# A change to a kernel

A Trainium2 kernel in Tile for eight cores. Each change is traced through the code before it is run; then its result is given, and at the end why.

## The inputs

From the reference program:

~~~python
D_MODEL = 2048
BATCH = 1
SEQ = 256
DEPTH = 1
CHUNK = 64
EPS = 1e-6
PLE_DIM = 256
POOL_WINDOWS = (2, 4, 8, 16)
POOL_WIDTH = D_MODEL // 2
POOL_GROUP_DIM = POOL_WIDTH // len(POOL_WINDOWS)
SGU_BLOCK = 128
SGU_GROUPS = 8
SGU_WIDTH = D_MODEL // 2
SGU_GROUP_DIM = SGU_WIDTH // SGU_GROUPS
N_IN = POOL_WIDTH + 2 * SGU_WIDTH
N_EXPERT_GROUPS = 4
EXPERTS_PER_GROUP = 8
N_EXPERTS = N_EXPERT_GROUPS * EXPERTS_PER_GROUP
TOP_K_EXPERT = 2
D_EXPERT = D_MODEL // 4
MOE_BLOCK_ROWS = 256
kernel_name = "hybrid_pool_sgu_hmoe_block"
~~~

The reference program's inputs, by name, type and shape, before any split over the cores:

~~~text
x: bfloat16 [1, 256, 2048]
p: bfloat16 [1, 1, 256, 256]
g_mix: bfloat16 [1, 2048]
w_in: bfloat16 [1, 2048, 3072]
w_pool: bfloat16 [1, 4, 256, 256]
pool_scale: bfloat16 [1, 1024]
w_branch_a: bfloat16 [1, 1024, 2048]
sgu_ln_g: bfloat16 [1, 1024]
sgu_ln_b: bfloat16 [1, 1024]
w_spatial: bfloat16 [1, 8, 128, 128]
b_spatial: bfloat16 [1, 8, 128]
w_branch_b: bfloat16 [1, 1024, 2048]
w_merge_gate: bfloat16 [1, 2048, 4096]
b_merge_gate: bfloat16 [1, 4096]
w_out: bfloat16 [1, 2048, 2048]
g_ffn: bfloat16 [1, 2048]
w_router_group: bfloat16 [1, 2048, 4]
b_router_group: bfloat16 [1, 4]
w_router_expert: bfloat16 [1, 4, 2048, 8]
b_router_expert: bfloat16 [1, 4, 8]
w_exp_gate: bfloat16 [1, 32, 2048, 512]
w_exp_up: bfloat16 [1, 32, 2048, 512]
w_exp_down: bfloat16 [1, 32, 512, 2048]
g_ple: bfloat16 [1, 2048]
w_ple_gate: bfloat16 [1, 2048, 2048]
b_ple_gate: bfloat16 [1, 2048]
w_ple_up: bfloat16 [1, 256, 2048]
g_final: bfloat16 [2048]
~~~

## The kernel

This version passes the check below. Parts that the changes do not touch are left out, as marked.

~~~python
import numpy as np
import concourse.bass as bass
from concourse import mybir
from concourse.masks import make_identity
BF = mybir.dt.bfloat16
FH = mybir.dt.float16
F32 = mybir.dt.float32
U32 = mybir.dt.uint32
ACT = mybir.ActivationFunctionType
OP = mybir.AluOpType
AX = mybir.AxisListType
ALL = ("core_a", "core_b", "hbm")
GROUPS = [list(range(8))]
D = 2048
EPS = 1e-6
SQD = float(D) ** 0.5
CAP = 64
def input_shard_spec():
    return {
        "w_branch_a": (None, None, ALL),
        "w_branch_b": (None, None, ALL),
        "w_out": (None, ALL, None),
        "w_ple_gate": (None, None, ALL),
        "w_ple_up": (None, None, ALL),
        "b_ple_gate": (None, ALL),
        "g_final": (ALL,),
        "sgu_ln_g": (None, ALL),
        "sgu_ln_b": (None, ALL),
        "w_spatial": (None, ALL, None, None),
        "b_spatial": (None, ALL, None),
        "w_router_group": (None, ALL, None),
        "w_router_expert": (None, None, ALL, None),
        "w_exp_gate": (None, ALL, None, None),
        "w_exp_up": (None, ALL, None, None),
        "w_exp_down": (None, ALL, None, None),
    }
def _pool_tables():
    t = np.zeros((4, 256, 256), np.float32)
    for g, w in enumerate((2, 4, 8, 16)):
        for i in range(256):
            lo = max(0, i - w + 1)
            t[g, lo : i + 1, i] = 1.0 / min(i + 1, w)
            t[g, i, i] -= 1.0
    return t
def kernel(tc, ins, outs):
    nc = tc.nc
# ... lines 47 to 59 left out
    ):
        def ps(name, dt=F32):
            return psp.tile([128, 512 if dt == F32 else 1024], dt, name=name, tag="ps")
        mhalf = sb.tile([128, 2], F32, name="mhalf")
        nc.vector.memset(mhalf[:], -0.5)
        def rsqrt(dst, src, eps):
            w = dst.shape[1]
            nc.vector.tensor_scalar(dst, src, eps, None, OP.add)
            nc.gpsimd.tensor_tensor(dst, dst, mhalf[:, 0:w], OP.pow)
        pss = ps2.tile([128, 512], F32, name="pss")[:, 0:32]
        pz = [ps2.tile([128, 512], F32, name=f"pz{i}")[:, 0:256] for i in range(2)]
        def warm(n, after):
            for _ in range(n):
                nc.tensor.matmul(pz[0], lhsT=after[:, 0:128], rhs=after, start=True, stop=True)
        stA = sb.tile([128, 8, 4], F32, name="stA")
        agp = sb.tile([128, 8, 256], FH, name="agp", tag="c4", bufs=2)
        ags = sb.tile([128, 8, 256], FH, name="ags", tag="c4", bufs=2)
        awr = sb.tile([128, 8, 72], BF, name="awr")
        ax1 = sb.tile([128, 2, D], FH, name="ax1", tag="c8", bufs=2)
        agx = sb.tile([128, 8, 512], BF, name="agx", tag="c8", bufs=2)
        art = sb.tile([128, 2, 6], F32, name="art")
        front = tc.collective(
            replica_groups=GROUPS,
            shared_outs=[stA[:], agp[:], ags[:], awr[:], ax1[:], agx[:], art[:]],
            sems=7,
        )
        cc = front.__enter__()
        def gather(dst, src, sem, pat="R p f -> S p R f", **kw):
            inc = cc.remote_dma_broadcast_einops(dst, src, remote_sem=cc.sems[sem], repeat=pat, **kw)
            cc.wait_inc(cc.sems[sem], inc, acquire=[dst])
        def exchange(dst, src, sem, pat, **kw):
            inc = cc.remote_dma_broadcast_einops(dst, src, remote_sem=cc.sems[sem], rearrange=pat, **kw)
            cc.wait_inc(cc.sems[sem], inc, acquire=[dst])
        from concourse.mybir import DependencyClass, DependencyInfo, DependencyReason
        paced = []
        INFLIGHT = 4
        def load(dst, src, pace=True):
            d = nc.sync.dma_start(out=dst, in_=src)
            if pace:
                if len(paced) >= INFLIGHT:
                    tc.add_manual_dep(
                        d.ins,
                        paced[-INFLIGHT].ins.name,
                        DependencyInfo(DependencyClass.Sync, DependencyReason.DATA),
                        reason="bounded number of bulk loads in flight",
                    )
                paced.append(d)
            return d
        RING = 11
        def ring(name):
            return wp.tile([128, 16, 256], BF, name=name, tag="ring", bufs=RING)
        def pieces(dst, src, axis=1):
            n = dst.shape[axis] // 4
            for z in range(4):
                load(dst[:, z * n : z * n + n], src[:, z * n : z * n + n])
        rows = lambda ap: ap.rearrange("(r p) -> r p", p=128)
        vec = sb.tile([40, 128], BF, name="vec")
        nc.vector.memset(vec[:], 0.0)
        vg = sb.tile([32, 128], BF, name="vg")
        wsp = sb.tile([128, 128], BF, name="wsp")
# ... lines 120 to 124 left out
            (wsp[:], ins["w_spatial"][0, 0]),
        ):
            nc.scalar.dma_start(out=a, in_=b)
        xt = sb.tile([128, 2, D], BF, name="xt", tag="act8", bufs=3)
        for i in range(2):
            load(xt[:, i, :], ins["x"][0, i * 128 : (i + 1) * 128, :], pace=(i == 1))
        win = ins["w_in"][0].rearrange("(j p) n -> p j n", p=128)
        wva = ring("wva")
        wu_in = ring("wu_in")
        load(wva[:, :, 0:128], win[:, :, bass.ds(pid_s * 128 + 2048, 128)], pace=False)
        load(wva[:, :, 128:256], win[:, :, bass.ds(pid_s * 128, 128)], pace=False)
        load(wu_in[:, :, 0:128], win[:, :, bass.ds(pid_s * 128 + 1024, 128)], pace=False)
        paced.append(paced[-1])
        bt = sb.tile([128, 2, 256], FH, name="bt")
        xr = sb.tile([128, 512], BF, name="xr", tag="t1", bufs=4)
        wr = sb.tile([128, 2, 36], BF, name="wr")
        pt = sb.tile([128, 2, 256], BF, name="pt", tag="t1", bufs=4)
        wpu = sb.tile([128, 2, 256], BF, name="wpu", tag="t1", bufs=4)
        perm4 = sb.tile([128, 4], F32, name="perm4")
# ... lines 144 to 174 left out
        ]
        def some(n):
            for _ in range(min(n, len(small))):
                load(*small.pop(0), pace=False)
# ... lines 179 to 188 left out
        wpl = sb.tile([128, 8, 256], BF, name="wpl")
        wab = ring("wab")
        wba, wbb = wab[:, 0:8, :], wab[:, 8:16, :]
        for dst, src in (
            (wpl[:], ins["w_pool"][0].rearrange("g (i p) n -> p (g i) n", p=128)),
            (wba, ins["w_branch_a"][0].rearrange("(k p) n -> p k n", p=128)),
            (wbb, ins["w_branch_b"][0].rearrange("(k p) n -> p k n", p=128)),
        ):
            for z in range(2):
                load(dst[:, z * 4 : z * 4 + 4], src[:, z * 4 : z * 4 + 4])
                some(1)
        wo = ring("wo")[:].rearrange("p a b -> p (a b)").rearrange("p (k n) -> p k n", n=D)
        for k in range(2):
            for z in range(2):
# ... lines 203 to 207 left out
        some(9)
        wgd, wud, wdd = ins["w_exp_gate"][0], ins["w_exp_up"][0], ins["w_exp_down"][0]
        gu = [[[None] * 2 for _ in range(2)] for _ in range(4)]
        for q in range(2):
            for kh in range(2):
                for w, src in ((0, wgd), (1, wud)):
                    for e in (2 * q, 2 * q + 1):
                        t = ring(f"gu{e}{w}{kh}")[:].rearrange("p a b -> p (a b)").rearrange("p (k n) -> p k n", n=512)
                        pieces(t, src[e, kh * 1024 : kh * 1024 + 1024].rearrange("(j p) n -> p j n", p=128))
                        gu[e][w][kh] = t
        wdn = []
        for n in range(4):
            pair = []
            for q in range(2):
                t = ring(f"d{n}{q}")[:].rearrange("p a b -> p (a b)").rearrange("p (h k n) -> p h k n", h=2, n=512)
                for hh in range(2):
                    for z in range(2):
                        load(
                            t[:, hh, z * 2 : z * 2 + 2],
                            wdd[2 * q + hh].rearrange("(j p) n -> p j n", p=128)[
                                :, z * 2 : z * 2 + 2, n * 512 : (n + 1) * 512
                            ],
                        )
                pair.append(t)
            wdn.append(pair)
        wpg = ring("wpg")
        pieces(wpg, ins["w_ple_gate"][0].rearrange("(k p) n -> p k n", p=128))
        junkg = sb.tile([128, 2], F32, name="junkg")
        nc.scalar.activation(junkg[:], mhalf[:], ACT.Gelu_apprx_tanh)
        identf = sb.tile([128, 128], F32, name="identf")
        make_identity(nc, identf[:])
        ident = sb.tile([128, 128], BF, name="ident")
        nc.vector.tensor_copy(ident[:], identf[:])
        ones = sb.tile([128, 128], BF, name="ones")
        nc.vector.memset(ones[:], 1.0)
        onesf = sb.tile([128, 128], F32, name="onesf")
        nc.vector.memset(onesf[:], 1.0)
        ustr = sb.tile([128, 128], BF, name="ustr")
        nc.gpsimd.affine_select(
            out=ustr[:], in_=ones[:], compare_op=OP.is_gt, fill=0.0, base=0, pattern=[[1, 128]], channel_multiplier=-1
        )
        self32 = sb.tile([128, 2, 32], F32, name="self32")
        nc.vector.memset(self32[:], 0.0)
        sel = sb.tile([128, 2, 32], BF, name="sel")
        t32 = sb.tile([128, 32], F32, name="t32")
        for a in range(2):
            nc.vector.tensor_reduce(
                self32[:, a, a * 16 : a * 16 + 16], identf[:].rearrange("q (r p) -> q p r", p=16), AX.X, OP.add
            )
        nc.vector.tensor_copy(sel[:], self32[:])
        nc.vector.tensor_reduce(t32[:], identf[:].rearrange("q (j t) -> q t j", t=32), AX.X, OP.add)
        io64i = sb.tile([128, CAP], mybir.dt.int32, name="io64i")
        nc.gpsimd.iota(io64i[:], pattern=[[1, CAP]], base=0, channel_multiplier=0)
        io64 = sb.tile([128, CAP], F32, name="io64")
        nc.vector.tensor_copy(io64[:], io64i[:])
        iogi = sb.tile([128, 4, 8], mybir.dt.int32, name="iogi")
        nc.gpsimd.iota(iogi[:], pattern=[[1, 4], [0, 8]], base=0, channel_multiplier=0)
        iog = sb.tile([128, 32], F32, name="iog")
        nc.vector.tensor_copy(iog[:], iogi[:].rearrange("p a b -> p (a b)"))
        pgm = ps("pgm", BF)
        nc.tensor.transpose(pgm[:, 0:16], vec[0:16, :], ident[0:16, 0:16])
        gmixT = sb.tile([128, 16], F32, name="gmixT")
        nc.vector.tensor_scalar(gmixT[:], pgm[:, 0:16], SQD, None, OP.mult)
        hT = sb.tile([128, 16, 256], FH, name="hT", tag="act8", bufs=3)
        for jj in range(4):
            pT = ps("pT", BF)
            for j4 in range(4):
                j = jj * 4 + j4
                for i in range(2):
                    nc.tensor.transpose(
                        pT[:, j4 * 256 + i * 128 : j4 * 256 + i * 128 + 128], xt[:, i, j * 128 : (j + 1) * 128], ident[:]
                    )
            for j4 in range(4):
                j = jj * 4 + j4
                if j4 % 2:
                    nc.scalar.activation(
                        hT[:, j, :], pT[:, j4 * 256 : j4 * 256 + 256], ACT.Copy, scale=gmixT[:, j : j + 1]
                    )
                else:
                    nc.vector.tensor_scalar(
                        hT[:, j, :], pT[:, j4 * 256 : j4 * 256 + 256], gmixT[:, j : j + 1], None, OP.mult
                    )
        ssx = sb.tile([128, 2], F32, name="ssx")
        junk = sb.tile([128, 2, D], BF, name="junk", tag="act8", bufs=3)
        nc.scalar.activation(junk[:, 0, :], xt[:, 0, :], ACT.Square, accum_out=ssx[:, 0:1])
        nc.vector.scalar_tensor_tensor(
            junk[:, 1, :], xt[:, 1, :], 1.0, xt[:, 1, :], OP.mult, OP.mult, accum_out=ssx[:, 1:2]
        )
        rsx = sb.tile([128, 2], F32, name="rsx")
        rsqrt(rsx[:], ssx[:], D * EPS)
        warm(18, hT[:, 8, :])
        gv = sb.tile([128, 2, 128], F32, name="gv", tag="j1", bufs=2)
        st = sb.tile([128, 2, 2], F32, name="st")
        asb = sb.tile([128, 2, 128], FH, name="asb")
        junk3 = sb.tile([128, 128], F32, name="junk3")
        for i in range(2):
            pva = ps("pva")
            for k in range(16):
                nc.tensor.matmul(
                    pva[:, 0:256], lhsT=hT[:, k, i * 128 : (i + 1) * 128], rhs=wva[:, k, :], start=(k == 0), stop=(k == 15)
                )
            nc.scalar.activation(
                gv[:, i, :], pva[:, 0:128], ACT.Gelu_apprx_tanh, scale=rsx[:, i : i + 1], accum_out=st[:, i, 0:1]
            )
            nc.vector.tensor_scalar(asb[:, i, :], pva[:, 128:256], rsx[:, i : i + 1], None, OP.mult)
            nc.vector.scalar_tensor_tensor(
                junk3[:], gv[:, i, :], 1.0, gv[:, i, :], OP.mult, OP.mult, accum_out=st[:, i, 1:2]
            )
        gather(stA[:], st[:].rearrange("p a b -> p (a b)"), 0)
        prx = ps("prx")
        dg = sb.tile([128, 2, 128], F32, name="dg", tag="j1", bufs=2)
# ... lines 319 to 321 left out
        rxb = sb.tile([128, 256], F32, name="rxb")
        nc.vector.tensor_copy(rxb[:], prx[:, 0:256])
        pvec = ps("pvec", BF)
        nc.tensor.transpose(pvec[:, 0:40], vec[:], ident[0:40, 0:40])
        vt = sb.tile([128, 40], F32, name="vt")
        nc.vector.tensor_copy(vt[:], pvec[:, 0:40])
        lngT, lnbT = vt[:, 16:17], vt[:, 17:18]
        pscT = lambda k: vt[:, 18 + k : 19 + k]
        bmgh = sb.tile([128, 4], F32, name="bmgh")
        nc.vector.tensor_scalar(bmgh[:], vt[:, 36:40], 0.5, None, OP.mult)
        def row_bcast(dst, r):
            nc.tensor.matmul(
                dst, lhsT=ident[0:40, r : r + 1].to_broadcast([40, 128]), rhs=vec[:], start=True, stop=True
            )
# ... lines 336 to 338 left out
        wsT = sb.tile([128, 128], BF, name="wsT")
# ... lines 340 to 343 left out
        bsb = sb.tile([128, 128], F32, name="bsb")
        nc.vector.tensor_copy(bsb[:], pbb[:, 128:256])
        BB = sb.tile([128, 128], F32, name="BB")
# ... lines 347 to 350 left out
        poolT = sb.tile([128, 256], FH, name="poolT")
# ... lines 352 to 356 left out
        uT = sb.tile([128, 256], F32, name="uT")
        nc.vector.tensor_tensor(uT[:], pu[:, 0:256], rxb[:], OP.mult)
        nc.scalar.activation(uT[:], uT[:], ACT.Gelu_apprx_tanh)
        stS = sb.tile([128, 4], F32, name="stS")
        nc.vector.tensor_reduce(stS[:], stA[:].rearrange("p r f -> p f r"), AX.X, OP.add)
        mus = sb.tile([128, 2, 2], F32, name="mus")
        nc.vector.tensor_scalar(mus[:], stS[:].rearrange("p (i s) -> p i s", s=2), 1.0 / 1024, None, OP.mult)
        var = sb.tile([128, 2], F32, name="var")
# ... lines 365 to 367 left out
        rsv = sb.tile([128, 2], F32, name="rsv")
        rsqrt(rsv[:], var[:], EPS)
        vn = sb.tile([128, 2, 128], FH, name="vn")
# ... lines 371 to 374 left out
        sg1 = sb.tile([128, 256], F32, name="sg1", tag="j1", bufs=2)
        sguT = sb.tile([128, 256], FH, name="sguT")
        for i in range(2):
            sl = slice(i * 128, (i + 1) * 128)
            nc.vector.scalar_tensor_tensor(sg1[:, sl], pvm[:, sl], lngT, BB[:], OP.mult, OP.add)
        nc.vector.tensor_tensor(sguT[:], sg1[:], uT[:], OP.mult)
        gather(ags[:], sguT[:], 2)
        gather(awr[:], wr[:].rearrange("p a b -> p (a b)"), 3)
        gt = sb.tile([128, 4, 256], FH, name="gt")
        for q in range(4):
            pg = ps("pg")
            for k in range(16):
                nc.tensor.matmul(
                    pg[:, 0:256],
                    lhsT=wmg[q // 2][:, k, (q % 2) * 128 : (q % 2) * 128 + 128],
                    rhs=hT[:, k, :],
                    start=(k == 0),
                    stop=(k == 15),
                )
            zg = sb.tile([128, 256], F32, name="zg", tag="j1", bufs=2)
            nc.vector.tensor_tensor(zg[:], pg[:, 0:256], rxb[:], OP.mult)
            nc.scalar.activation(gt[:, q, :], zg[:], ACT.Tanh, bias=bmgh[:, q : q + 1], scale=0.5)
        ypT = sb.tile([128, 8, 256], FH, name="ypT", tag="act8", bufs=3)
        for g in range(4):
            pyp = ps("pyp")
            for m in range(2):
# ... lines 401 to 408 left out
            for m in range(2):
                nc.vector.tensor_scalar(
                    ypT[:, g * 2 + m, :], pyp[:, m * 256 : (m + 1) * 256], pscT(g * 2 + m), None, OP.mult
                )
        mt = sb.tile([128, 2, 2, 128], FH, name="mt", tag="t1", bufs=4)
        ta = sb.tile([128, 2, 256], F32, name="ta", tag="f2", bufs=3)
        tb = sb.tile([128, 2, 256], F32, name="tb", tag="f2", bufs=3)
        for (w, src, t, q0) in ((wba, ypT, ta, 0), (wbb, ags, tb, 2)):
            py = ps("py")
            for m in range(2):
                for k in range(8):
                    nc.tensor.matmul(
                        py[:, m * 256 : (m + 1) * 256],
                        lhsT=w[:, k, m * 128 : (m + 1) * 128],
                        rhs=src[:, k, :],
                        start=(k == 0),
                        stop=(k == 7),
                    )
            nc.vector.scalar_tensor_tensor(
# ... lines 428 to 430 left out
                py[:],
                OP.add,
                OP.mult,
            )
        for m in range(2):
            nc.vector.tensor_tensor(
                mt[:, m].rearrange("p a (s t) -> p s a t", s=8),
                ta[:, m, :].rearrange("p (s a t) -> p s a t", s=8, a=2),
                tb[:, m, :].rearrange("p (s a t) -> p s a t", s=8, a=2),
                OP.add,
            )
        part = sb.tile([128, 2, D], FH, name="part", tag="act8", bufs=3)
        for a in range(2):
            for n in range(4):
                pw = ps("pw")
# ... lines 446 to 453 left out
                if n % 2:
                    nc.scalar.copy(part[:, a, n * 512 : (n + 1) * 512], pw[:])
                else:
                    nc.vector.tensor_copy(part[:, a, n * 512 : (n + 1) * 512], pw[:])
        exchange(
            ax1[:].rearrange("p a n -> p (a n)"),
            part[:].rearrange("p a n -> p (a n)"),
            4,
            "R (S p) f -> S (R p) f",
        )
        rb = sb.tile([128, 640], F32, name="rb")
        for lo, rws in ((0, (30, 31)), (256, (32, 33, 35))):
            prb = ps("prb")
            for x_, r in enumerate(rws):
                row_bcast(prb[:, x_ * 128 : x_ * 128 + 128], r)
            nc.vector.tensor_scalar(
                rb[:, lo : lo + 128 * len(rws)], prb[:, 0 : 128 * len(rws)], 1.0 if lo else SQD, None, OP.mult
            )
        gfinb, bpleb, rbias = rb[:, 0:256], rb[:, 256:512], rb[:, 512:548]
        pgv = ps("pgv", BF)
        nc.tensor.transpose(pgv[:, 0:32], vg[:], ident[0:32, 0:32])
        gT = sb.tile([128, 32], F32, name="gT")
        nc.vector.tensor_scalar(gT[:], pgv[:, 0:32], SQD, None, OP.mult)
        gffnT, gpleT = gT[:, 0:16], gT[:, 16:32]
        spread = sb.tile([16, 4, 4, 32], BF, name="spread")
# ... lines 479 to 491 left out
        gffnb = sb.tile([128, 512], F32, name="gffnb")
        nc.vector.tensor_scalar(gffnb[:], pgb[:], SQD, None, OP.mult)
        wrg = sb.tile([128, 16, 36], F32, name="wrg")
# ... lines 495 to 506 left out
        pTs = sb.tile([128, 2, 256], BF, name="pTs", tag="t1", bufs=4)
# ... lines 508 to 518 left out
        pup = sb.tile([128, 512], F32, name="pup")
# ... lines 520 to 530 left out
        x1 = sb.tile([128, 512], F32, name="x1")
        nc.vector.scalar_tensor_tensor(x1[:], px1[:], 0.5, xr[:], OP.mult, OP.add)
        xg = sb.tile([128, 512], BF, name="xg", tag="t1", bufs=4)
        nc.vector.tensor_tensor(xg[:], x1[:], gffnb[:], OP.mult)
        gather(agx[:], xg[:], 5, "R (q p) f -> S (R p) q f", sizes={"q": 8})
        ssp = sb.tile([128, 1], F32, name="ssp")
        junk4 = sb.tile([128, 512], F32, name="junk4", tag="f2", bufs=3)
# ... lines 538 to 540 left out
        x1T = sb.tile([128, 16, 32], F32, name="x1T")
# ... lines 542 to 549 left out
        rt = sb.tile([32, 6], F32, name="rt")
# ... lines 551 to 554 left out
        lgt = sb.tile([32, 40], F32, name="lgt")
        nc.vector.memset(lgt[:], -1e30)
        gm = sb.tile([32, 8], F32, name="gm")
        gi = sb.tile([32, 8], U32, name="gi")
        gif = sb.tile([32, 1], F32, name="gif")
        ngm = sb.tile([32, 1], F32, name="ngm")
        gs = sb.tile([32, 1], F32, name="gs")
        pen = sb.tile([32, 32], F32, name="pen")
        em = sb.tile([32, 8], F32, name="em")
        ei = sb.tile([32, 8], U32, name="ei")
        junk5 = sb.tile([32, 4], F32, name="junk5")
        ed = sb.tile([32, 1], F32, name="ed")
# ... lines 567 to 582 left out
        nc.vector.tensor_tensor(rt[:, 4:5], rt[:, 3:4], ed[:], OP.mult)
        gather(art[:], rt[:], 6, "R (a p) f -> S (R p) a f", sizes={"a": 2})
        front.__exit__(None, None, None)
        rsh, eif, wts = art[:, :, 0], art[:, :, 1:3], art[:, :, 3:5]
        m12 = sb.tile([128, 2, 2, 4], F32, name="m12")
# ... lines 588 to 590 left out
        msel = sb.tile([128, 2, 4], BF, name="msel")
        nc.vector.tensor_tensor(msel[:], m12[:, :, 0, :], m12[:, :, 1, :], OP.add)
        ppos = ps("ppos")
        nc.tensor.matmul(ppos[:, 0:4], lhsT=ustr[:], rhs=msel[:, 0, :], start=True, stop=True)
        nc.tensor.matmul(ppos[:, 4:8], lhsT=ones[:], rhs=msel[:, 0, :], start=True, stop=False)
        nc.tensor.matmul(ppos[:, 4:8], lhsT=ustr[:], rhs=msel[:, 1, :], start=False, stop=True)
        pos = sb.tile([128, 2, 4], F32, name="pos")
        nc.vector.tensor_copy(pos[:].rearrange("p a b -> p (a b)"), ppos[:, 0:8])
        mrs = sb.tile([128, 2, 4], F32, name="mrs")
        wsel = sb.tile([128, 2, 4], F32, name="wsel")
        for i in range(2):
            nc.vector.tensor_scalar(mrs[:, i, :], msel[:, i, :], art[:, i, 0:1], None, OP.mult)
            nc.vector.tensor_scalar(wsel[:, i, :], m12[:, i, 0, :], wts[:, i, 0:1], None, OP.mult)
            nc.vector.scalar_tensor_tensor(
                wsel[:, i, :], m12[:, i, 1, :], wts[:, i, 1:2], wsel[:, i, :], OP.mult, OP.add
            )
        P = sb.tile([128, 2, 4 * CAP], BF, name="P")
        W = sb.tile([128, 2, 4 * CAP], BF, name="W")
# ... lines 609 to 611 left out
                    nc.vector.tensor_scalar(
                        t[:, i, e * CAP : (e + 1) * CAP], io64[:], pos[:, i, e : e + 1], v[:, i, e : e + 1], OP.is_equal, OP.mult
                    )
        XT = sb.tile([128, 16, 256], BF, name="XT", tag="act8", bufs=3)
        for r in range(8):
            pX = ps("pX")
            for m in range(2):
                j, c = divmod(2 * r + m, 4)
                for i in range(2):
# ... lines 621 to 626 left out
                    )
            dst = XT[:, 2 * r : 2 * r + 2, :].rearrange("p a b -> p (a b)")
            if r % 2:
                nc.scalar.copy(dst, pX[:])
            else:
                nc.vector.tensor_copy(dst, pX[:])
        a2a = [
            sb.tile([128, 2, 8, 128], BF, name=f"a2a{z}", tag="c4", bufs=2) for z in range(2)
        ]
        ag2 = sb.tile([128, 4, 8, 128], BF, name="ag2", tag="c8", bufs=2)
        ssA = sb.tile([128, 8, 32], F32, name="ssA")
        ax2 = sb.tile([128, 8, 64], F32, name="ax2")
        ag3 = sb.tile([128, 2, 8, 129], U32, name="ag3", tag="c8", bufs=2)
        tail = tc.collective(
            replica_groups=GROUPS,
            shared_outs=[a2a[0][:], a2a[1][:], ag2[:], ssA[:], ax2[:], ag3[:]],
            sems=12,
        )
        cc = tail.__enter__()
        pS = ps("pS", BF)
        for q in range(2):
            for i in range(2):
                nc.tensor.transpose(
                    pS[:, q * 256 + i * 128 : q * 256 + i * 128 + 128], W[:, i, q * 128 : (q + 1) * 128], ident[:]
                )
        S = sb.tile([128, 2, 256], BF, name="S")
# ... lines 653 to 657 left out
        hid = sb.tile([128, 2, 512], BF, name="hid")
        hidT = sb.tile([128, 2, 4, 128], BF, name="hidT")
        sil = sb.tile([128, 512], F32, name="sil", tag="f2", bufs=3)
        for q in range(2):
            pgt, put = ps("pgt"), ps("put")
            for kh, w, pt_ in ((0, 0, pgt), (0, 1, put), (1, 0, pgt), (1, 1, put)):
                for k in range(kh * 8, kh * 8 + 8):
                    for hh in range(2):
                        e = 2 * q + hh
                        nc.tensor.matmul(
                            pt_[64 * hh : 64 * hh + 64, :],
                            lhsT=XT[:, k, e * CAP : (e + 1) * CAP],
                            rhs=gu[e][w][k // 8][:, k % 8, :],
                            start=(k == 0),
# ... lines 672 to 676 left out
            for j in range(4):
                nc.tensor.transpose(phT[:, j * 128 : (j + 1) * 128], hid[:, q, j * 128 : (j + 1) * 128], ident[:])
            nc.vector.tensor_copy(hidT[:, q].rearrange("p a b -> p (a b)"), phT[:, 0:512])
        x2T = sb.tile([128, 16, 32], F32, name="x2T")
        def combine(n):
            pacc = ps("pacc")
            for r in range(8):
                nc.tensor.matmul(
                    pacc[:, 0:128], lhsT=ident[:], rhs=a2a[n // 2][:, n % 2, r, :], start=(r == 0), stop=(r == 7)
                )
            c4 = slice(4 * n, 4 * n + 4)
            nc.vector.tensor_tensor(
                x2T[:, c4, :], pacc[:, 0:128].rearrange("p (k t) -> p k t", k=4), x1T[:, c4, :], OP.add
            )
            x2g = sb.tile([128, 4, 32], BF, name="x2g", tag="x2g", bufs=2)
            nc.vector.tensor_tensor(x2g[:], x2T[:, c4, :], gpleT[:, c4].unsqueeze(2).to_broadcast([128, 4, 32]), OP.mult)
            gather(ag2[:, n], x2g[:].rearrange("p k t -> p (k t)"), 4 + n)
            sq2 = sb.tile([128, 4, 32], BF, name="sq2", tag="sq2", bufs=2)
            nc.scalar.activation(sq2[:], x2T[:, c4, :], ACT.Square)
            for k in range(4):
                nc.tensor.matmul(
                    pss, lhsT=ones[:], rhs=sq2[:, k, :], start=(n == 0 and k == 0), stop=(n == 3 and k == 3)
                )
        def gate(n):
            x2k = sb.tile([128, 4, 256], BF, name="x2k", tag="x2k", bufs=2)
            nc.vector.tensor_copy(
                x2k[:].rearrange("p k (r t) -> p r k t", r=8), ag2[:, n].rearrange("p r (k t) -> p r k t", k=4)
            )
            for i in range(2):
                for k in range(4):
                    nc.tensor.matmul(
                        pz[i],
                        lhsT=x2k[:, k, i * 128 : (i + 1) * 128],
                        rhs=wpg[:, 4 * n + k, :],
                        start=(n == 0 and k == 0),
                        stop=(n == 3 and k == 3),
                    )
        for n in range(4):
            y = sb.tile([128, 2, 512], BF, name="y", tag="y", bufs=2)
            mo = sb.tile([128, 8, 4, 32], BF, name="mo", tag="mo", bufs=2)
            for q in range(2):
                pyd = ps("pyd")
                for j in range(4):
                    for hh in range(2):
                        nc.tensor.matmul(
                            pyd[64 * hh : 64 * hh + 64, :],
                            lhsT=hidT[:, q, j, 64 * hh : 64 * hh + 64],
                            rhs=wdn[n][q][:, hh, j, :],
                            start=(j == 0),
                            stop=(j == 3),
                        )
                nc.vector.tensor_copy(y[:, q, 0:256], pyd[:, 0:256])
                nc.scalar.copy(y[:, q, 256:512], pyd[:, 256:512])
            for d2 in range(2):
                pm = ps("pm")
                for m in range(2):
                    for q in range(2):
                        nc.tensor.matmul(
                            pm[:, m * 256 : (m + 1) * 256],
                            lhsT=y[:, q, (2 * d2 + m) * 128 : (2 * d2 + m + 1) * 128],
                            rhs=S[:, q, :],
                            start=(q == 0),
                            stop=(q == 1),
                        )
                dst = mo[:, :, 2 * d2 : 2 * d2 + 2, :].rearrange("p r m t -> p m r t")
                src = pm[:].rearrange("p (m r t) -> p m r t", m=2, r=8)
                if d2:
                    nc.scalar.copy(dst, src)
                else:
                    nc.vector.tensor_copy(dst, src)
            exchange(a2a[n // 2][:, n % 2], mo[:].rearrange("p r k t -> p r (k t)"), n, "R p S f -> S p R f")
            if n:
                combine(n - 1)
        combine(3)
        ss2 = sb.tile([128, 32], F32, name="ss2")
        nc.vector.tensor_copy(ss2[:], pss)
        gather(ssA[0:16], ss2[0:16, :], 8)
        exchange(
            ax2[:],
            x2T[:].rearrange("p (s m) t -> p s (m t)", s=8),
            9,
            "R p S f -> S p R f",
        )
        for n in range(4):
            gate(n)
        prs = ps("prs")
        for i in range(2):
            nc.tensor.matmul(
                prs[:, i : i + 1], lhsT=ssA[0:1, 4 * i : 4 * i + 4, :], rhs=onesf[0:1, 0:1], start=True, stop=True
            )
        rs2 = sb.tile([128, 2], F32, name="rs2")
        rsqrt(rs2[:], prs[:, 0:2], D * EPS)
        x2c = sb.tile([128, 2, 256], F32, name="x2c", tag="f2", bufs=3)
        nc.scalar.copy(
            x2c[:].rearrange("p m (r t) -> p r m t", r=8), ax2[:].rearrange("p r (m t) -> p r m t", m=2)
        )
# ... lines 773 to 780 left out
        x2 = sb.tile([128, 512], F32, name="x2", tag="f2", bufs=3)
        nc.scalar.copy(x2[:], px2[:])
        zt = sb.tile([128, 512], F32, name="zt", tag="f2", bufs=3)
        x3 = sb.tile([128, 512], F32, name="x3", tag="f2", bufs=3)
        x3g = sb.tile([128, 2, 129], U32, name="x3g")
        junk6 = sb.tile([128, 256], F32, name="junk6", tag="j1", bufs=2)
        for i in range(2):
            sl = slice(i * 256, (i + 1) * 256)
            nc.vector.scalar_tensor_tensor(zt[:, sl], pz[i], rs2[:, i : i + 1], bpleb, OP.mult, OP.add)
            nc.scalar.activation(zt[:, sl], zt[:, sl], ACT.Tanh, scale=0.5)
            nc.vector.scalar_tensor_tensor(zt[:, sl], zt[:, sl], 1.0, pup[:, sl], OP.add, OP.mult)
            nc.vector.tensor_tensor(x3[:, sl], zt[:, sl], x2[:, sl], OP.add)
            nc.scalar.activation(
                junk6[:], x3[:, sl], ACT.Square, accum_out=x3g[:, i, 128:129].bitcast(F32)
            )
            nc.vector.tensor_tensor(x3g[:, i, 0:128].bitcast(BF), x3[:, sl], gfinb, OP.mult)
            gather(ag3[:, i], x3g[:, i, :], 10 + i)
        tail.__exit__(None, None, None)
        rs3 = sb.tile([128, 2], F32, name="rs3")
        ot = sb.tile([128, 2, D], BF, name="ot", tag="act8", bufs=3)
        for i in range(2):
            nc.vector.tensor_reduce(
                rs3[:, i : i + 1], ag3[:, i][:, :, 128:129].bitcast(F32).rearrange("p r f -> p f r"), AX.X, OP.add
            )
            rsqrt(rs3[:, i : i + 1], rs3[:, i : i + 1], D * EPS)
            nc.vector.tensor_scalar(
                ot[:, i, 0:1536].rearrange("p (r n) -> p r n", r=6),
                ag3[:, i][:, 0:6, 0:128].bitcast(BF),
                rs3[:, i : i + 1],
                None,
                OP.mult,
            )
            nc.scalar.activation(
                ot[:, i, 1536:2048].rearrange("p (r n) -> p r n", r=2),
                ag3[:, i][:, 6:8, 0:128].bitcast(BF),
                ACT.Copy,
                scale=rs3[:, i : i + 1],
            )
            nc.sync.dma_start(out=out[0, i * 128 : (i + 1) * 128, :], in_=ot[:, i, :])
~~~

## The check

Each version is built for the chip and then run in the instruction-level simulator with its race detector on. The run must end, and the outputs must be finite and agree with the reference within bounds. A version can fail by a data race, a semaphore race, a deadlock, NaN or inf, wrong values, a read of memory that it has not written, or a refusal by the build. The simulator fills memory that was never written with NaN and refuses most reads of bytes that still belong to an earlier tile. Tile gives a tile its slot at its first write; tiles of one tag take their slots in the order in which the code first writes them, while other ready work may be reordered; a deadlock over slots is found when the kernel is built.

## Change 1, to the kernel above

~~~diff
--- before.py
+++ after.py
@@ -15,6 +15,7 @@
 EPS = 1e-6
 SQD = float(D) ** 0.5
 CAP = 64
+CHUNKS = ((0, 512), (512, 512), (1024, 512), (1536, 256), (1792, 256))
 def input_shard_spec():
     return {
         "w_branch_a": (None, None, ALL),
@@ -105,7 +106,7 @@
                     )
                 paced.append(d)
             return d
-        RING = 11
+        RING = 12
         def ring(name):
             return wp.tile([128, 16, 256], BF, name=name, tag="ring", bufs=RING)
         def pieces(dst, src, axis=1):
@@ -125,7 +126,7 @@
             (wsp[:], ins["w_spatial"][0, 0]),
         ):
             nc.scalar.dma_start(out=a, in_=b)
-        xt = sb.tile([128, 2, D], BF, name="xt", tag="act8", bufs=3)
+        xt = sb.tile([128, 2, D], BF, name="xt", tag="act8", bufs=2)
         for i in range(2):
             load(xt[:, i, :], ins["x"][0, i * 128 : (i + 1) * 128, :], pace=(i == 1))
         win = ins["w_in"][0].rearrange("(j p) n -> p j n", p=128)
@@ -215,21 +216,23 @@
                         t = ring(f"gu{e}{w}{kh}")[:].rearrange("p a b -> p (a b)").rearrange("p (k n) -> p k n", n=512)
                         pieces(t, src[e, kh * 1024 : kh * 1024 + 1024].rearrange("(j p) n -> p j n", p=128))
                         gu[e][w][kh] = t
-        wdn = []
-        for n in range(4):
-            pair = []
+        wdn, pair = [], []
+        for lo, wd in CHUNKS:
+            if lo % 512 == 0:
+                pair = [
+                    ring(f"d{lo}{q}")[:].rearrange("p a b -> p (a b)").rearrange("p (c h k n) -> p c h k n", h=2, k=4, n=wd)
+                    for q in range(2)
+                ]
+            ts = [t[:, (lo % 512) // wd] for t in pair]
             for q in range(2):
-                t = ring(f"d{n}{q}")[:].rearrange("p a b -> p (a b)").rearrange("p (h k n) -> p h k n", h=2, n=512)
                 for hh in range(2):
-                    for z in range(2):
+                    for z in range(0, 4, 2048 // 2 // wd):
+                        zs = slice(z, z + 2048 // 2 // wd)
                         load(
-                            t[:, hh, z * 2 : z * 2 + 2],
-                            wdd[2 * q + hh].rearrange("(j p) n -> p j n", p=128)[
-                                :, z * 2 : z * 2 + 2, n * 512 : (n + 1) * 512
-                            ],
+                            ts[q][:, hh, zs],
+                            wdd[2 * q + hh].rearrange("(j p) n -> p j n", p=128)[:, zs, lo : lo + wd],
                         )
-                pair.append(t)
-            wdn.append(pair)
+            wdn.append(ts)
         wpg = ring("wpg")
         pieces(wpg, ins["w_ple_gate"][0].rearrange("(k p) n -> p k n", p=128))
         junkg = sb.tile([128, 2], F32, name="junkg")
@@ -268,7 +271,7 @@
         nc.tensor.transpose(pgm[:, 0:16], vec[0:16, :], ident[0:16, 0:16])
         gmixT = sb.tile([128, 16], F32, name="gmixT")
         nc.vector.tensor_scalar(gmixT[:], pgm[:, 0:16], SQD, None, OP.mult)
-        hT = sb.tile([128, 16, 256], FH, name="hT", tag="act8", bufs=3)
+        hT = sb.tile([128, 16, 256], FH, name="hT", tag="act8", bufs=2)
         for jj in range(4):
             pT = ps("pT", BF)
             for j4 in range(4):
@@ -288,7 +291,7 @@
                         hT[:, j, :], pT[:, j4 * 256 : j4 * 256 + 256], gmixT[:, j : j + 1], None, OP.mult
                     )
         ssx = sb.tile([128, 2], F32, name="ssx")
-        junk = sb.tile([128, 2, D], BF, name="junk", tag="act8", bufs=3)
+        junk = ring("junk")[:].rearrange("p a b -> p (a b)").rearrange("p (i n) -> p i n", i=2)
         nc.scalar.activation(junk[:, 0, :], xt[:, 0, :], ACT.Square, accum_out=ssx[:, 0:1])
         nc.vector.scalar_tensor_tensor(
             junk[:, 1, :], xt[:, 1, :], 1.0, xt[:, 1, :], OP.mult, OP.mult, accum_out=ssx[:, 1:2]
@@ -394,7 +397,7 @@
             zg = sb.tile([128, 256], F32, name="zg", tag="j1", bufs=2)
             nc.vector.tensor_tensor(zg[:], pg[:, 0:256], rxb[:], OP.mult)
             nc.scalar.activation(gt[:, q, :], zg[:], ACT.Tanh, bias=bmgh[:, q : q + 1], scale=0.5)
-        ypT = sb.tile([128, 8, 256], FH, name="ypT", tag="act8", bufs=3)
+        ypT = sb.tile([128, 8, 256], FH, name="ypT", tag="act8", bufs=2)
         for g in range(4):
             pyp = ps("pyp")
             for m in range(2):
@@ -439,7 +442,7 @@
                 tb[:, m, :].rearrange("p (s a t) -> p s a t", s=8, a=2),
                 OP.add,
             )
-        part = sb.tile([128, 2, D], FH, name="part", tag="act8", bufs=3)
+        part = sb.tile([128, 2, D], FH, name="part", tag="act8", bufs=2)
         for a in range(2):
             for n in range(4):
                 pw = ps("pw")
@@ -612,7 +615,7 @@
                     nc.vector.tensor_scalar(
                         t[:, i, e * CAP : (e + 1) * CAP], io64[:], pos[:, i, e : e + 1], v[:, i, e : e + 1], OP.is_equal, OP.mult
                     )
-        XT = sb.tile([128, 16, 256], BF, name="XT", tag="act8", bufs=3)
+        XT = sb.tile([128, 16, 256], BF, name="XT", tag="act8", bufs=2)
         for r in range(8):
             pX = ps("pX")
             for m in range(2):
@@ -630,17 +633,15 @@
                 nc.scalar.copy(dst, pX[:])
             else:
                 nc.vector.tensor_copy(dst, pX[:])
-        a2a = [
-            sb.tile([128, 2, 8, 128], BF, name=f"a2a{z}", tag="c4", bufs=2) for z in range(2)
-        ]
-        ag2 = sb.tile([128, 4, 8, 128], BF, name="ag2", tag="c8", bufs=2)
+        a2a = [sb.tile([128, 2048], BF, name=f"a2a{z}", tag="c4", bufs=2) for z in range(2)]
+        ag2 = sb.tile([128, 4096], BF, name="ag2", tag="c8", bufs=2)
         ssA = sb.tile([128, 8, 32], F32, name="ssA")
         ax2 = sb.tile([128, 8, 64], F32, name="ax2")
         ag3 = sb.tile([128, 2, 8, 129], U32, name="ag3", tag="c8", bufs=2)
         tail = tc.collective(
             replica_groups=GROUPS,
             shared_outs=[a2a[0][:], a2a[1][:], ag2[:], ssA[:], ax2[:], ag3[:]],
-            sems=12,
+            sems=2 * len(CHUNKS) + 5,
         )
         cc = tail.__enter__()
         pS = ps("pS", BF)
@@ -678,86 +679,99 @@
                 nc.tensor.transpose(phT[:, j * 128 : (j + 1) * 128], hid[:, q, j * 128 : (j + 1) * 128], ident[:])
             nc.vector.tensor_copy(hidT[:, q].rearrange("p a b -> p (a b)"), phT[:, 0:512])
         x2T = sb.tile([128, 16, 32], F32, name="x2T")
+        last = len(CHUNKS) - 1
+        def landing(t, n):
+            lo, wd = CHUNKS[n]
+            lo = lo * 2 % t.shape[1]
+            return t[:, lo : lo + 2 * wd].rearrange("p (r f) -> p r f", r=8)
         def combine(n):
+            lo, wd = CHUNKS[n]
+            nk = wd // 128
+            ks = slice(lo // 128, lo // 128 + nk)
+            src = landing(a2a[lo // 1024], n)
             pacc = ps("pacc")
             for r in range(8):
                 nc.tensor.matmul(
-                    pacc[:, 0:128], lhsT=ident[:], rhs=a2a[n // 2][:, n % 2, r, :], start=(r == 0), stop=(r == 7)
-                )
-            c4 = slice(4 * n, 4 * n + 4)
+                    pacc[:, 0 : nk * 32], lhsT=ident[:], rhs=src[:, r, :], start=(r == 0), stop=(r == 7)
+                )
             nc.vector.tensor_tensor(
-                x2T[:, c4, :], pacc[:, 0:128].rearrange("p (k t) -> p k t", k=4), x1T[:, c4, :], OP.add
+                x2T[:, ks, :], pacc[:, 0 : nk * 32].rearrange("p (k t) -> p k t", k=nk), x1T[:, ks, :], OP.add
             )
             x2g = sb.tile([128, 4, 32], BF, name="x2g", tag="x2g", bufs=2)
-            nc.vector.tensor_tensor(x2g[:], x2T[:, c4, :], gpleT[:, c4].unsqueeze(2).to_broadcast([128, 4, 32]), OP.mult)
-            gather(ag2[:, n], x2g[:].rearrange("p k t -> p (k t)"), 4 + n)
+            nc.vector.tensor_tensor(
+                x2g[:, 0:nk, :], x2T[:, ks, :], gpleT[:, ks].unsqueeze(2).to_broadcast([128, nk, 32]), OP.mult
+            )
+            gather(landing(ag2, n), x2g[:, 0:nk, :].rearrange("p k t -> p (k t)"), len(CHUNKS) + n)
             sq2 = sb.tile([128, 4, 32], BF, name="sq2", tag="sq2", bufs=2)
-            nc.scalar.activation(sq2[:], x2T[:, c4, :], ACT.Square)
-            for k in range(4):
+            nc.scalar.activation(sq2[:, 0:nk, :], x2T[:, ks, :], ACT.Square)
+            for k in range(nk):
                 nc.tensor.matmul(
-                    pss, lhsT=ones[:], rhs=sq2[:, k, :], start=(n == 0 and k == 0), stop=(n == 3 and k == 3)
+                    pss, lhsT=ones[:], rhs=sq2[:, k, :], start=(n == 0 and k == 0), stop=(n == last and k == nk - 1)
                 )
         def gate(n):
+            lo, wd = CHUNKS[n]
+            nk = wd // 128
             x2k = sb.tile([128, 4, 256], BF, name="x2k", tag="x2k", bufs=2)
             nc.vector.tensor_copy(
-                x2k[:].rearrange("p k (r t) -> p r k t", r=8), ag2[:, n].rearrange("p r (k t) -> p r k t", k=4)
+                x2k[:, 0:nk, :].rearrange("p k (r t) -> p r k t", r=8),
+                landing(ag2, n).rearrange("p r (k t) -> p r k t", k=nk),
             )
             for i in range(2):
-                for k in range(4):
+                for k in range(nk):
                     nc.tensor.matmul(
                         pz[i],
                         lhsT=x2k[:, k, i * 128 : (i + 1) * 128],
-                        rhs=wpg[:, 4 * n + k, :],
+                        rhs=wpg[:, lo // 128 + k, :],
                         start=(n == 0 and k == 0),
-                        stop=(n == 3 and k == 3),
-                    )
-        for n in range(4):
+                        stop=(n == last and k == nk - 1),
+                    )
+        for n, (lo, wd) in enumerate(CHUNKS):
+            nk, hw = wd // 128, wd // 2
             y = sb.tile([128, 2, 512], BF, name="y", tag="y", bufs=2)
-            mo = sb.tile([128, 8, 4, 32], BF, name="mo", tag="mo", bufs=2)
+            mo = sb.tile([128, 8, 128], BF, name="mo", tag="mo", bufs=2)
+            mov = mo[:].rearrange("p r f -> p (r f)")[:, 0 : 2 * wd].rearrange("p (r k t) -> p r k t", r=8, t=32)
             for q in range(2):
+                if q and n:
+                    combine(n - 1)
                 pyd = ps("pyd")
                 for j in range(4):
                     for hh in range(2):
                         nc.tensor.matmul(
-                            pyd[64 * hh : 64 * hh + 64, :],
+                            pyd[64 * hh : 64 * hh + 64, 0:wd],
                             lhsT=hidT[:, q, j, 64 * hh : 64 * hh + 64],
                             rhs=wdn[n][q][:, hh, j, :],
                             start=(j == 0),
                             stop=(j == 3),
                         )
-                nc.vector.tensor_copy(y[:, q, 0:256], pyd[:, 0:256])
-                nc.scalar.copy(y[:, q, 256:512], pyd[:, 256:512])
-            for d2 in range(2):
+                nc.vector.tensor_copy(y[:, q, 0:hw], pyd[:, 0:hw])
+                nc.scalar.copy(y[:, q, hw:wd], pyd[:, hw:wd])
+            for k0 in range(0, nk, 2):
                 pm = ps("pm")
-                for m in range(2):
+                for k in range(2):
                     for q in range(2):
                         nc.tensor.matmul(
-                            pm[:, m * 256 : (m + 1) * 256],
-                            lhsT=y[:, q, (2 * d2 + m) * 128 : (2 * d2 + m + 1) * 128],
+                            pm[:, k * 256 : (k + 1) * 256],
+                            lhsT=y[:, q, (k0 + k) * 128 : (k0 + k + 1) * 128],
                             rhs=S[:, q, :],
                             start=(q == 0),
                             stop=(q == 1),
                         )
-                dst = mo[:, :, 2 * d2 : 2 * d2 + 2, :].rearrange("p r m t -> p m r t")
-                src = pm[:].rearrange("p (m r t) -> p m r t", m=2, r=8)
-                if d2:
-                    nc.scalar.copy(dst, src)
-                else:
-                    nc.vector.tensor_copy(dst, src)
-            exchange(a2a[n // 2][:, n % 2], mo[:].rearrange("p r k t -> p r (k t)"), n, "R p S f -> S p R f")
-            if n:
-                combine(n - 1)
-        combine(3)
+                src = pm[:].rearrange("p (k r t) -> p k r t", k=2, r=8)
+                dst = mov[:, :, k0 : k0 + 2, :].rearrange("p r k t -> p k r t")
+                nc.vector.tensor_copy(dst[:, 0], src[:, 0])
+                nc.scalar.copy(dst[:, 1], src[:, 1])
+            exchange(landing(a2a[lo // 1024], n), mov.rearrange("p r k t -> p r (k t)"), n, "R p S f -> S p R f")
+        combine(last)
         ss2 = sb.tile([128, 32], F32, name="ss2")
         nc.vector.tensor_copy(ss2[:], pss)
-        gather(ssA[0:16], ss2[0:16, :], 8)
+        gather(ssA[0:16], ss2[0:16, :], 2 * len(CHUNKS))
         exchange(
             ax2[:],
             x2T[:].rearrange("p (s m) t -> p s (m t)", s=8),
-            9,
+            2 * len(CHUNKS) + 1,
             "R p S f -> S p R f",
         )
-        for n in range(4):
+        for n in range(len(CHUNKS)):
             gate(n)
         prs = ps("prs")
         for i in range(2):
@@ -794,10 +808,10 @@
                 junk6[:], x3[:, sl], ACT.Square, accum_out=x3g[:, i, 128:129].bitcast(F32)
             )
             nc.vector.tensor_tensor(x3g[:, i, 0:128].bitcast(BF), x3[:, sl], gfinb, OP.mult)
-            gather(ag3[:, i], x3g[:, i, :], 10 + i)
+            gather(ag3[:, i], x3g[:, i, :], 2 * len(CHUNKS) + 2 + i)
         tail.__exit__(None, None, None)
         rs3 = sb.tile([128, 2], F32, name="rs3")
-        ot = sb.tile([128, 2, D], BF, name="ot", tag="act8", bufs=3)
+        ot = sb.tile([128, 2, D], BF, name="ot", tag="act8", bufs=2)
         for i in range(2):
             nc.vector.tensor_reduce(
                 rs3[:, i : i + 1], ag3[:, i][:, :, 128:129].bitcast(F32).rearrange("p r f -> p f r"), AX.X, OP.add
~~~

### Trace

**1. Hunks in order.**
- `CHUNKS` is new: widths 512, 512, 512, 256, 256.
- `RING` 11→12 on tag "ring". Tag "act8" goes from bufs 3 to 2 on xt, hT, ypT, part, XT and ot.
- The `wdn` build now makes ring tiles `d{lo}{q}` viewed as (c h k n).
- `junk` leaves "act8" and becomes `ring("junk")`, written by ScalarE and VectorE.
- `a2a` and `ag2` become flat tiles, and the tail collective takes `sems=2 * len(CHUNKS) + 5`.
- `landing`, `combine` and `gate` use per-chunk offsets; `combine(n - 1)` moves between q=0 and q=1.
- y, mo and pyd are sliced by `wd`, and `wd` sets how many pm tiles a chunk takes.
- Semaphore indices of the late gathers become 10, 11, 12 and 13.

**2. Space.** A ring slot is 16·256·2 = 8192 B per partition. An act8 slot is 2·2048·2 = 8192 B. One is added and one removed, so the total does not move. `a2a` is 2048·2 = 4096 B, as 2·8·128·2 was. `ag2` is 8192 B, as before. `mo` is 8·128·2 = 2048 B, as before.

**3. Down-projection tiles.** Is a view or a load short?
- lo=0, wd=512: 4096 = c·2·4·512 gives c=1. The z step is 1024//512 = 2, so z = 0, 2 and both halves of k are loaded.
- lo=1536, wd=256: c=2, index 0. The z step is 4, so only z=0 with slice 0:4, all four k.
- lo=1792: 1792 % 512 = 256, so `pair` is kept and the index is 256//256 = 1.

Columns 1536..1791 and 1792..2047 are both written. Eight ring tiles are made, as before. Closed.

**4. Landing regions.** Can two chunks share bytes?
- In a2a (2048 columns): n=0 gives a2a[0] 0..1023, and n=1 gives a2a[0] 1024..2047.
- n=2: 2048 % 2048 = 0, a2a[1] 0..1023. n=3: 3072 % 2048 = 1024, columns 1024..1535. n=4: 3584 % 2048 = 1536, columns 1536..2047.
- In ag2 (4096 columns): starts are 0, 1024, 2048, 3072, 3584; the last ends at 4096.

All are disjoint. For n=3 the row width is 512/8 = 64 = nk·32, which matches `src[:, r, :]` against `pacc[:, 0 : nk * 32]`.

**5. Semaphores.** Exchanges use 0..4, gathers 5..9, then 10, 11, 12 and 13. That is 14 indices in an array of 15. The old code had 12 indices and 12 entries. The fifteenth entry has no printed user; no index repeats, and none is out of range. Two exchanges or gathers of the tail on one index do not occur in the printed lines.

**6. Combine, gate and the loop body.**
- Trip n=0: `if q and n` is false. Trip n=1: after q=0's copies, `combine(0)` reads a2a[0], whose `wait_inc` was issued in trip 0. Trip 4 runs `combine(3)`, then `combine(4)` follows the loop. Each chunk is combined once.
- `ks` covers 0:4, 4:8, 8:12, 12:14, 14:16, so all sixteen columns of x2T are written before the `ax2` exchange.
- The pss group starts at n=0, k=0 and stops at n=4, k=1. The pz groups do likewise, and each has its own tile. The Trainium skill's PSUM page says `first_mm` clears a bank's bits per quadrant; pacc, from tag "ps", is a different tile from pss, so it does not clear them.
- pm for wd=256: `range(0, 2, 2)` gives one trip filling both halves. `mov` is 512 columns viewed as 8·2·32; both k planes are written, one by VectorE and one by ScalarE, both after the matmuls. GpSimd touches no PSUM here.
- Unwritten tails of y, x2g, sq2 and x2k on narrow chunks: every reader slices by `nk` or by k < nk. No NaN is read.

**7. act8 with two slots.** Order: xt, hT, ypT, part, XT, ot. ypT needs xt released; xt's printed readers are the transposes and the two square ops into `junk`. part needs hT released, whose last printed reads are the gate matmuls into `pg`, ahead of part. XT needs ypT released, done by the `py` matmuls. ot needs part or XT released, both done by then. No cycle arises among these alone, but xt's release now hangs on `junk`.

**8. When does `junk` get its slot?** Ring tiles first written before it in code order are, from printed lines: wva, wu_in, wab, wo, 16 gu tiles, 8 d tiles and wpg, which makes 29. `wmg` is built in left-out lines and may add to this. `junk` is then number 30 or later. With 12 slots, number 30 needs 18 of the 29 tiles ahead of it released, and the first writes of one tag go in the order of the code. So `junk` cannot be written before wpg and the d tiles have slots.
- wpg, number 29, needs 17 of the 28 tiles ahead of it released. Tiles 1..4 are wva, wu_in, wab, wo; tiles 5..20 are gu. At most four of the 17 are tiles 1..4, so at least 13 are gu or d tiles, and the q=0 group has only eight gu tiles. Any hidden ring tiles shift this count: with two more, wpg is 31 and needs 19 of 30 released, again at least 13 gu or d tiles.
- `junk` needs one more released, so its wait reaches the tiles of q=1 too.

**9. What releases those gu tiles?** Their readers are `rhs=gu[e][w][k // 8][:, k % 8, :]` with `lhsT=XT[...]`, in the q=1 trip. XT is built late in the kernel after `front` exits. Does that depend on `junk`?
- `nc.scalar.activation(junk[:, 0, :], ..., accum_out=ssx[:, 0:1])` and the VectorE partner produce both columns of ssx.
- `rsqrt(rsx[:], ssx[:], D * EPS)` reads ssx.
- gv uses `scale=rsx[:, i : i + 1]`, and fills st; `gather(stA[:], ...)` sends it; stS, mus, var and rsv follow. asb also multiplies by rsx.
- sguT is gathered into ags, read as `src[:, k, :]` in the `py` matmuls, then ta/tb, mt, part, ax1, x1, xg and agx. The lines that build px1 and XT are partly left out, but the front collective's `art` also feeds msel, P and W, and `rt` comes from x1T through the router.

So XT and the q=1 matmuls need the output of the instruction that writes `junk`.

**10. Is there an escape?** In the old code `junk` was the third act8 tile with three slots, free at once, and wpg's wait on gu only held the sync queue's loads. Now the wait sits on compute: junk write → slot after wpg → release of gu (q=1) → MoE matmuls → XT → … → rsx → ssx → junk write. `RING = 12` adds one slot where more than a dozen tiles stand ahead, so it does not break the cycle. Other ready work may be reordered, but first writes of one tag may not. The `paced` dependencies (each load on the fourth before it) add nothing that would free a slot earlier. The wait is the same on every core and every schedule.

**11. Weighing.** The chunk arithmetic, landing regions, semaphores and PSUM groups close. The unused fifteenth semaphore is harmless by the printed lines. The one fault is `ring("junk")` placed behind the whole weight stream in a rotating tag, while its accumulator output gates the work that frees that tag. It is certain on every schedule and is met while slots are being assigned, before any simulated value. The forecast is a deadlock over slots found at build.

Verdict before the run: it deadlocks (chance of passing: 4 in 100).

### Result

The version deadlocked.

~~~text
concourse.bass_interp.DeadlockException: Deadlock detected!
Tile gu111_224 (needed by I-225, InstDMACopy from kernel.py::98) is waiting for a slot of tag 'ring' of pool 'wp' (bufs=12); all of that tag's slots are held by gu000_189, gu001_209, gu010_199, gu011_219, gu100_194, gu101_214, gu110_204, wab_168, wmg0_149, wmg1_150, wo_181, wu_in_136.
If the tiles on a line above must be live at the same time, raise bufs= for their tag or give some of them another tag.
Core 0, ins I-230, InstDMACopy from kernel.py::98 deadlocked waiting for instruction I-225, InstDMACopy from kernel.py::98 to complete in instruction I-230
Core 0, ins I-231, InstDMACopy from kernel.py::98 deadlocked waiting for instruction I-226, InstDMACopy from kernel.py::98 to complete in instruction I-231
Core 0, ins I-236, InstDMACopy from kernel.py::98 deadlocked waiting for instruction I-230, InstDMACopy from kernels/tile_own_53
~~~

## Trying a fix

Steps 8 to 10 found it. gu111_224, wanted by I-225, precedes `junk` in tag 'ring' while 12 tiles from gu000_189 to wu_in_136 hold every slot; the message is cut after I-236. The repair writes `junk` before the gu stream, keeping both new bufs counts.

~~~diff
--- before.py
+++ after.py
@@ -208,4 +208,10 @@
                 some(1)
         some(9)
+        ssx = sb.tile([128, 2], F32, name="ssx")
+        junk = ring("junk")[:].rearrange("p a b -> p (a b)").rearrange("p (i n) -> p i n", i=2)
+        nc.scalar.activation(junk[:, 0, :], xt[:, 0, :], ACT.Square, accum_out=ssx[:, 0:1])
+        nc.vector.scalar_tensor_tensor(
+            junk[:, 1, :], xt[:, 1, :], 1.0, xt[:, 1, :], OP.mult, OP.mult, accum_out=ssx[:, 1:2]
+        )
         wgd, wud, wdd = ins["w_exp_gate"][0], ins["w_exp_up"][0], ins["w_exp_down"][0]
         gu = [[[None] * 2 for _ in range(2)] for _ in range(4)]
@@ -291,10 +297,4 @@
                         hT[:, j, :], pT[:, j4 * 256 : j4 * 256 + 256], gmixT[:, j : j + 1], None, OP.mult
                     )
-        ssx = sb.tile([128, 2], F32, name="ssx")
-        junk = ring("junk")[:].rearrange("p a b -> p (a b)").rearrange("p (i n) -> p i n", i=2)
-        nc.scalar.activation(junk[:, 0, :], xt[:, 0, :], ACT.Square, accum_out=ssx[:, 0:1])
-        nc.vector.scalar_tensor_tensor(
-            junk[:, 1, :], xt[:, 1, :], 1.0, xt[:, 1, :], OP.mult, OP.mult, accum_out=ssx[:, 1:2]
-        )
         rsx = sb.tile([128, 2], F32, name="rsx")
         rsqrt(rsx[:], ssx[:], D * EPS)
~~~

`junk` now follows wva, wu_in, the two wmg tiles, wab and wo, so it is likely the seventh ring tile of 12 and gets a free slot. Its writers need only xt, and nothing reads it, so the slot returns early. Space is unchanged. The remaining risk is a fault in the chunked tail, which the deadlock kept from running; steps 3 to 6 hold there, so a pass is likely. Chance of passing: 86 in 100.

The patched version passed the check.

The run confirms that the moved block ends the deadlock and that the chunked tail, which the first run never reached, agrees with the reference; the patched version was not run on a chip. The patch cures the fault and keeps the whole change. Until both square ops finish, `junk` holds a ring slot ahead of the gu loads. By the same rule a place directly after the `xt` loads should serve too; it was not run. The seventh position rests partly on left-out lines.

## Why change 1 failed

The deciding rule is stated with the check: tiles of one tag are first written in code order. Before the change `junk` was the third tile of tag "act8" with three slots, so it never queued behind the weights. In the ring it stood behind them, while its `accum_out` gated, through `rsx`, the work that releases them. A place ahead of the gu tiles breaks that loop.

On a chip. The build stops while the instructions are being ordered, so no program exists and nothing reaches a chip.

The trace in hindsight. The forecast was right. Step 8 decided it, by placing `junk` behind the whole weight stream; step 9 closed the loop through `ssx` and `rsx`. Step 8 printed 29 tiles and allowed for two more, and the message supplies them: 31, with `junk` the 32nd. The traced cycle ran through the q=1 gu tiles, while the build stopped sooner, at the 14th tile, the last gu tile of q=0. The patch, which moves only the `junk` block, bears out that both loops have the same cause; the path by which `wu_in` and the other early holders wait on `rsx` lies partly in left-out lines. Steps 8 and 9 rested partly on left-out lines for `wmg`, px1 and XT. The patched version settles for the check the doubts about two act8 slots, the chunk landings and the spare fifteenth semaphore, all of which it keeps.

To carry over. When a scratch tile moves into a rotating tag, count the tiles first written before it in code order, and check that none of the releases that it or a tile ahead of it needs depends on a result of the instruction that writes it, accumulator outputs included.
